# A change to a kernel

A Trainium2 kernel in raw Bass. Each change is traced through the code before it is run; then its result is given, and at the end why.

## The inputs

From the reference program:

~~~python
D_MODEL = 1024
BATCH = 1
SEQ = 1024
DEPTH = 1
CHUNK = 64
HEAD_DIM = 64
ATT_HEADS = (D_MODEL // 2) // HEAD_DIM
ATT_KV_HEADS = ATT_HEADS // 4
ATT_GROUP = ATT_HEADS // ATT_KV_HEADS
WINDOW = 128
WINDOW_CHUNKS = WINDOW // CHUNK
RWKV_HEADS = (D_MODEL // 2) // HEAD_DIM
ATT_WIDTH = ATT_HEADS * HEAD_DIM
KV_WIDTH = ATT_KV_HEADS * HEAD_DIM
RWKV_WIDTH = RWKV_HEADS * HEAD_DIM
MIX_WIDTH = ATT_WIDTH + RWKV_WIDTH
DECAY_LORA = 64
AAA_LORA = 64
GATE_LORA = 128
ATT_PROJ = ATT_WIDTH + 2 * KV_WIDTH
RWKV_PROJ = 3 * RWKV_WIDTH + DECAY_LORA + AAA_LORA + GATE_LORA
IN_PROJ = ATT_PROJ + RWKV_PROJ
ATT_SPLITS = [ATT_WIDTH, ATT_WIDTH + KV_WIDTH]
RWKV_SPLITS = [RWKV_WIDTH, 2 * RWKV_WIDTH, 3 * RWKV_WIDTH,
               3 * RWKV_WIDTH + DECAY_LORA, 3 * RWKV_WIDTH + DECAY_LORA + AAA_LORA]
D_FF = 2816
CONV_WIDTH = 3
NORM_EPS = 1e-6
GN_EPS = HEAD_DIM * 1e-5
kernel_name = "hymba_swa_sink_rwkv7_convglu_sandwich"
_drawn_inputs = setup_inputs
def setup_inputs(seed: int = 0) -> dict:
    key = jax.random.key(seed)
    ks = jax.random.split(key, 24)
    L = DEPTH
    nrm = lambda k, shape, scale: jax.random.normal(k, shape, jnp.float32) * scale
    gain = lambda k, n: 1.0 + nrm(k, (L, n), 0.02)
    return {
        "x": nrm(ks[0], (BATCH, SEQ, D_MODEL), 1.0),
        "norm_mix_pre": gain(ks[1], D_MODEL),
        "w_in": nrm(ks[2], (L, D_MODEL, IN_PROJ), D_MODEL ** -0.5),
        "attn_sinks": nrm(ks[3], (L, ATT_HEADS), 0.5),
        "rwkv_mu": jax.random.uniform(ks[4], (L, RWKV_PROJ), jnp.float32, 0.0, 1.0),
        "rwkv_w0": jax.random.uniform(ks[5], (L, RWKV_WIDTH), jnp.float32, -5.0, 1.0),
        "rwkv_w_w2": nrm(ks[6], (L, DECAY_LORA, RWKV_WIDTH), DECAY_LORA ** -0.5),
        "rwkv_a0": nrm(ks[7], (L, RWKV_WIDTH), 0.1),
        "rwkv_w_a2": nrm(ks[8], (L, AAA_LORA, RWKV_WIDTH), AAA_LORA ** -0.5),
        "rwkv_w_g2": nrm(ks[9], (L, GATE_LORA, RWKV_WIDTH), GATE_LORA ** -0.5),
        "rwkv_k_k": 0.85 + nrm(ks[10], (L, RWKV_WIDTH), 0.05),
        "rwkv_k_a": 1.0 + nrm(ks[11], (L, RWKV_WIDTH), 0.05),
        "rwkv_r_k": nrm(ks[12], (L, RWKV_HEADS, HEAD_DIM), 0.1),
        "rwkv_ln_w": gain(ks[13], RWKV_WIDTH),
        "rwkv_ln_b": nrm(ks[14], (L, RWKV_WIDTH), 0.01),
        "w_out": nrm(ks[15], (L, MIX_WIDTH, D_MODEL), MIX_WIDTH ** -0.5),
        "norm_mix_post": gain(ks[16], D_MODEL),
        "norm_ffn_pre": gain(ks[17], D_MODEL),
        "ffn_w_up": nrm(ks[18], (L, D_MODEL, 2 * D_FF), D_MODEL ** -0.5),
        "ffn_conv_w": nrm(ks[19], (L, CONV_WIDTH, 2 * D_FF), CONV_WIDTH ** -0.5),
        "ffn_conv_b": nrm(ks[20], (L, 2 * D_FF), 0.01),
        "ffn_w_down": nrm(ks[21], (L, D_FF, D_MODEL), D_FF ** -0.5),
        "norm_ffn_post": gain(ks[22], D_MODEL),
    }
def setup_inputs(seed=0):
    import zlib
    import numpy as np
    out = dict(_drawn_inputs(seed))
    spreads = {}
    factors = {'attn_sinks': 3.284,
     'rwkv_ln_w': 3.805,
     'rwkv_ln_b': 7.996,
     'norm_mix_post': 3.477,
     'norm_ffn_pre': 3.439,
     'ffn_conv_b': 6.858,
     'norm_ffn_post': 4.904}
    for name, (base, spread) in spreads.items():
        noise = np.random.default_rng([zlib.crc32(name.encode()), seed]).standard_normal(out[name].shape)
        drawn = base * np.exp(spread * noise) if base else spread * noise
        out[name] = __import__('jax').numpy.asarray(drawn.astype(out[name].dtype))
    for name, factor in factors.items():
        out[name] = (out[name] * factor).astype(out[name].dtype)
    return out
~~~

## The kernel

This version passes the check below. Parts that the changes do not touch are left out, as marked.

~~~python
from contextlib import ExitStack
import numpy as np
import concourse.bass as bass
from concourse import mybir
P = 128
D, SEQ, HALF, FF = 1024, 1024, 512, 2816
HALVES, NT = SEQ // HALF, HALF // P
KT = D // P
CH, HD, HEADS, NP = 64, 64, 8, 4
PJ = FF // P
WIN = 3 * CH
LEVELS = (1, 2, 4, 8, 16, 32)
RAWS, SPLITS = 4, 2
DECAY = float(np.exp(-0.5))
# ... lines 15 to 19 left out
MU, W0, A0, KK_, KA, CW, CB, RK = 0, 14, 18, 22, 26, 30, 30 + 6 * PJ, 30 + 8 * PJ
NPAR = RK + 8
# ... lines 22 to 26 left out
    def after(self, name, it=0):
        return self.base + self.names.index(name) + 1 + it * len(self.names)
    def end(self):
        return self.base + len(self.names) * self.times
    def step(self, name):
        assert self.names[self.at % len(self.names)] == name, (self.names[self.at % len(self.names)], name)
        self.at += 1
        return 1
# ... lines 35 to 37 left out
    vec = ["ms", "rstd", "xs0"] + [n for i in range(NT) for n in ([f"xs{i + 1}"] if i < 3 else []) + [f"lo{i}_0", f"lo{i}_1"]]
# ... lines 39 to 41 left out
def loop_steps(more, gated):
# ... lines 43 to 53 left out
    ready = ["E", "Ei", "Ep", "qs", "kw"]
    act = (["trA", "trV", "trK"] + (["gt"] if gated else []) + tr[1] + tr[2] + ["ex0", "ex1", "ex2", "ex3", "trB"] + (["gsq"] if gated else []) + tr[3]
           + (["gb"] if gated else [])
           + ["ex4", "ex5", "ex6", "ex7", "esink", "PT0"] + tr[4] + (["groot"] if gated else []) + ["PT1"] + tr[5]
           + ["X1", "PT2", "PT3", "TAT", "Ua0", "Ua1"] + (ready if more else []) + ["Ub0", "Ub1", "Y0", "Y"])
    vec = (["RT", "wend", "G0", "G1", "Y1_0", "TT1_0", "Y1_1", "TT1_1", "sb0", "sb1", "MKA0", "mx0", "mx1"]
           + lv[2] + ["sb2"] + tt[2] + ["mx2", "sb3", "mx3", "m", "nm", "sd", "MKA1"] + g0
           + lv[3] + ["MRB0"] + tt[3] + g1 + lv[4] + ["MRB1"] + tt[4] + lv[5] + ["MRK0"] + tt[5] + g2 + ["MRK1", "den", "rden"]
           + lv[6] + tt[6] + (["Lp"] if more else []) + ["bon", "Ha", "PV"]
           + (["AN", "BT", "KT", "Vst"] if more else []) + ["Hb"])
    pool = ["RK", "tab", "Wa"] + (["glw", "glb", "gbv", "gg"] if gated else []) + ["BV", "Wb"] + (["KP", "BP"] if more else [])
    return pe, act, vec, pool
def plan(sems):
    npe, nact, nvec = norm_steps()
    units = [f"u{u}" for u in range(20)]
    shift = [f"{k}{n}" for n in range(4) for k in "bdsc"]
    both = [f"{k}{n}" for n in range(4) for k in "se"]
    first = ["s0", "s1"]
# ... lines 72 to 85 stand in the diff
        "mix_end": (*loop_steps(False, True), 1),
        "gate": (["gp"] + [f"tr_{n}" for n in TURNS],
                 ["gb", "hi_a0", "gsq", "hi_a1"] + first + ["groot"] + [f"hi_{n}" for n in TURNS[2:]],
                 gate_steps(True)[0] + ["lo_a0"] + gate_steps(True)[1] + ["lo_a1"] + gate_steps(True)[2]
                 + [f"lo_{n}" for n in TURNS[2:]],
                 ["kT", "vA", "glw", "glb", "gbv", "gg"], 1),
        "out": (units[:8], [f"s{u}" for u in range(5)] + [f"qa{i}" for i in range(NT)] + ["s5", "s6", "s7"],
                [], units[:8], 1),
        "post": (npe, [f"qb{i}" for i in range(NT)] + ["proot", "sq0", "root0", "sq1", "root1", "hi0_0", "hi0_1",
                       "sq2", "root2", "sq3", "root3"] + [f"hi{i}_{b}" for i in range(1, NT) for b in range(2)],
                 ["ss", "pms", "prstd", "ma0", "mb0", "h0", "ma1", "mb1", "ma2", "mb2", "h2", "ms0", "rstd0", "xs0",
# ... lines 97 to 116 left out
    halves = []
    for hf in range(HALVES):
# ... lines 119 to 131 left out
def build(nc, a, out):
    with ExitStack() as ctx:
# ... lines 134 to 137 left out
        def sb(name, shape, dt=F32, at=None):
            size = int(np.prod(shape[1:])) * 4
            where = cursor[0] if at is None else at
            t = nc.alloc_sbuf_tensor_at("s_" + name, list(shape), dt, offset=where)
            if at is None:
                cursor[0] = where + (size + 31) // 32 * 32
            return t
        bank = [ctx.enter_context(nc.psum_tensor(f"bank{b}", [P, 512], F32)) for b in range(8)]
        par = sb("par", [P, NPAR])
# ... lines 147 to 156 left out
        vA = sb("vA", [P, NT + 1, P])
# ... lines 158 to 169 left out
        rkv = sb("rkv", [P, 3, NT, 512])
        sig = sb("sig", [P, NT, 512])
        L = sb("L", [P, NT, 512])
        av = sb("av", [P, NT, 512])
        kk = sb("kk", [P, NT, 512])
        qT = sb("qT", [P, NT, 512])
        rows_y, rows_a, bv = rkv[:, 0], rkv[:, 2], qT
        sg = sb("sg", [P, HALF])
        spread = sb("spread", [8, NP, P])
# ... lines 179 to 181 left out
        lora = sb("lora", [P, 512])
        wg2 = sb("wg2", [P, 512])
        mid = cursor[0]
        wa = sb("wa", [P, HALF])
        gd = sb("gd", [P, HALF])
        vT = sb("vT", [P, HALF])
        th = sb("th", [HD, HALF])
        shr = [sb(f"shr{n}", [P, 1 + HALF]) for n in range(2)]
        shd = sb("shd", [P, HALF])
        rn = sb("rn", [8, 3, HALF])
        sq = [sb(f"sq{p}", [P, HALF]) for p in range(NP)]
        endB = cursor[0]
        cursor[0] = xhi_at
        pr = sb("pr", [P, HEADS, 2 * P])
# ... lines 196 to 202 stand in the diff
        G, MKA, MRB, MRK = (sb(n, [P, 2, NP, P]) for n in ("G", "MKA", "MRB", "MRK"))
        assert cursor[0] <= xhi_at
        cursor[0] = mid
        At, Kt, Bt, Vt = (sb(n, [P, 512]) for n in ("At", "Kt", "Bt", "Vt"))
        Yb, Tb, Tt = (sb(n, [P, 2, NP, P]) for n in ("Yb", "Tb", "Tt"))
        X1, U, TAT = (sb(n, [P, 512]) for n in ("X1", "U", "TAT"))
        kw = sb("kw", [P, WIN])
# ... lines 210 to 215 stand in the diff
        ghi = sb("ghi", [P, PJ, HALF], F32R)
        glo = sb("glo", [P, PJ, HALF], F32R)
        hres = sb("hres", [P, NT, D])
# ... lines 219 to 225 left out
        jk = nc.alloc_sbuf_tensor_at("s_jk", [P, D], F32, offset=xhi_at + KT * HALF * 4)
# ... lines 227 to 235 left out
        halves, order = plan(sems)
        pe_steps, act_steps, vec_steps, pool_steps = (sems[n] for n in ("pe", "act", "vec", "pool"))
        def after(hf, phase, eng, name, it=0):
            return halves[hf][phase][eng].after(name, it)
# ... lines 240 to 253 left out
            def after(self, name):
                return self.steps.after(name, self.it)
        def begin(e, hf, phase, me):
            steps = halves[hf][phase]
            if hf or phase != "norm":
                e.wait_ge(pe_steps, steps["pe"].base)
                e.wait_ge(act_steps, steps["act"].base)
            e.wait_ge(vec_steps, steps["vec"].base)
            e.wait_ge(pool_steps, steps["pool"].base)
        w1 = a["w_in"].rearrange("(k p) n -> p k n", p=P)
        wo = a["w_out"]
        wu = a["ffn_w_up"].rearrange("(k p) n -> p k n", p=P)
        wd = a["ffn_w_down"].rearrange("(k p) n -> p k n", p=P)
        UNITS = {"rkv": (4, 3), "lora": (4, 1), "q": (4, 1), "out": (8, 1), "up": (4, PJ // 2), "down0": (11, 1), "down1": (11, 1)}
# ... lines 268 to 273 stand in the diff
            for ph, (n, times) in UNITS.items():
                per = [sum(loads(ph, u) for u in range(s, n, RAWS)) for s in range(RAWS)]
                first[hf, ph] = (list(count), per)
                count = [c + p_ * times for c, p_ in zip(count, per)]
        def landed(hf, ph, u, it=0):
# ... lines 279 to 282 left out
        def slot_before(hf, ph, u, it, ring):
# ... lines 284 to 290 left out
            before = stream[stream.index(ph) - 1]
# ... lines 292 to 303 left out
        def split_hi(e, hf, ph, u, it, st, name):
            e.wait_ge(w_in_[u % RAWS], landed(hf, ph, u, it))
            used = slot_before(hf, ph, u, it, SPLITS)
            if used:
                e.wait_ge(pe_steps, after(used[0], used[1], "pe", f"u{used[2]}", used[3]))
            e.activation(whi[u % SPLITS][:], raw[u % RAWS][:], ACT.Copy).then_inc(act_steps, st.step(name))
        def split_lo(e, hf, ph, u, it):
            e.wait_ge(act_steps, hi_done(hf, ph, u, it))
            e.tensor_tensor(wlo[u % SPLITS][:], raw[u % RAWS][:], whi[u % SPLITS][:].bitcast(F32),
                            ALU.subtract).then_inc(pool_steps, halves[hf][ph]["pool"].step(f"u{u}"))
        block = ctx.enter_context(nc.Block())
        @block.sync
        def _(e):
            for dst, src in ((par, "par"), (cst, "cst")):
                e.dma_start(dst[:], a[src]).then_inc(const_in, 16)
            def load(hf, ph, u, it, src, dst=None):
                used = slot_before(hf, ph, u, it, RAWS)
                if used:
                    e.wait_ge(pool_steps, after(used[0], used[1], "pool", f"u{used[2]}", used[3]))
# ... lines 323 to 337 left out
            for hf in range(HALVES):
# ... lines 339 to 344 left out
                before = halves[hf - 1]["last"] if hf else halves[hf]["norm"]
# ... lines 346 to 395 left out
        def _(e):
            e.wait_ge(const_in, 32)
            def turn(hf, ph, name, dst, pieces):
                for n, src in enumerate(pieces):
                    m = e.transpose(dst[:, P * n:P * n + P], src, ident)
                m.then_inc(pe_steps, halves[hf][ph]["pe"].step(name))
# ... lines 402 to 407 left out
            def columns(hf, ph, u, it, dst):
                e.wait_ge(pool_steps, after(hf, ph, "pool", f"u{u}", it))
                hi = whi[u % SPLITS][:].rearrange("p (k n) -> p k n", k=KT)
                lo = wlo[u % SPLITS][:].rearrange("p (k n) -> p k n", k=KT)
                for k in range(KT):
                    e.matmul(dst[:], hi[:, k, :], xhi[:, k, :], start=k == 0, stop=False)
                    e.matmul(dst[:], hi[:, k, :], xlo[:, k, :], start=False, stop=False)
                    m = e.matmul(dst[:], lo[:, k, :], xhi[:, k, :], start=False, stop=k == KT - 1)
                m.then_inc(pe_steps, halves[hf][ph]["pe"].step(f"u{u}"))
            def rows(hf, ph, u, it, lhs_hi, lhs_lo, k0, banks, first_k, last_k):
                e.wait_ge(pool_steps, after(hf, ph, "pool", f"u{u}", it))
# ... lines 419 to 425 left out
                        e.matmul(banks[i][:], lhs_hi[:, k, ts], lo[:, kk_, :], start=False, stop=False)
                        m = e.matmul(banks[i][:], lhs_lo[:, k, ts], hi[:, kk_, :], start=False, stop=k == last_k)
                m.then_inc(pe_steps, halves[hf][ph]["pe"].step(f"u{u}"))
# ... lines 429 to 439 stand in the diff
                    ps = slice(P * p, P * p + P)
                    e.matmul(bank[4][:], lora[0:HD, ps], th[:], start=True, stop=True).then_inc(pe_steps, st.step(f"w{p}"))
# ... lines 442 to 451 stand in the diff
                def rows_of(e_):
                    return slice(HD * e_, HD * e_ + HD)
                def block(x, h):
# ... lines 455 to 633 left out
            for hf in range(HALVES):
                if hf == 0:
                    begin(e, hf, "norm", "pe")
# ... lines 637 to 641 left out
                with e.Fori(0, 3) as g:
                    for u in range(4):
                        if u < 4:
                            e.wait_ge(act_steps, after(hf, "rkv", "act", f"e{u}", g - 1))
                        columns(hf, "rkv", u, g, bank[u])
                e.wait_ge(mix_in, 128 * (hf + 1))
# ... lines 648 to 657 stand in the diff
                    mix_tile(hf, "mix", t)
                mix_tile(hf, "mix_end", NT - 1)
                begin(e, hf, "gate", "pe")
                st = halves[hf]["gate"]["pe"]
                e.matmul(bank[7][:], sg[:, P * (NT - 1):P * NT], wg2[:], start=True, stop=True).then_inc(pe_steps, st.step("gp"))
                for n, name in enumerate(TURNS):
# ... lines 664 to 666 left out
                    if name == "y3":
                        e.wait_ge(pool_steps, after(hf, "gate", "pool", "gg"))
                    turn(hf, "gate", f"tr_{name}", bank[i], [(rows_y if n >= NT else rows_a)[:, i, P * k:P * k + P] for k in range(4)])
                begin(e, hf, "out", "pe")
# ... lines 671 to 692 left out
        def _(e):
            e.wait_ge(const_in, 32)
            def square(hf, ph, i, src, junk=jk):
                if i:
                    e.wait_ge(act_steps, after(hf, ph, "act", f"sq{i - 1}"))
                e.activation(junk[:], src[:, i, :], ACT.Square, accum_out=small[:, i:i + 1]).then_inc(act_steps, halves[hf][ph]["act"].step(f"sq{i}"))
            def root(hf, ph):
                e.wait_ge(vec_steps, after(hf, ph, "vec", "ms"))
                e.activation(small[:, 8:12], small[:, 4:8], ACT.Sqrt).then_inc(act_steps, halves[hf][ph]["act"].step("root"))
            def columns_hi(hf, ph, i):
                for b in range(2):
# ... lines 704 to 711 stand in the diff
                if ph != "prep":
                    e.wait_ge(vec_steps, after(hf, ph, "vec", "wend", it))
                    e.wait_ge(pool_steps, tile_counts(hf, ph, t - 1)[1]("pool", "BP"))
# ... lines 715 to 721 stand in the diff
                st = halves[hf][ph]["act"]
                done, last = tile_counts(hf, ph, t)
                def act(name, dst, src, fn=ACT.Copy, **kw):
                    e.activation(dst, src, fn, **kw).then_inc(act_steps, st.step(name))
                def tile(x):
                    return x[:, bass.ds(t, 1), :].rearrange("p a d -> p (a d)")
# ... lines 728 to 743 left out
                e.wait_ge(pool_steps, last("pool", "BV"))
# ... lines 745 to 785 left out
            for hf in range(HALVES):
# ... lines 787 to 797 left out
                def project(g, last):
                    for n in range(4):
                        if n < 2:
                            split_hi(e, hf, "rkv", n + 2, g, st, f"s{n}")
                        elif last:
                            split_hi(e, hf, "lora", n - 2, 0, st, f"s{n}")
                        else:
                            split_hi(e, hf, "rkv", n - 2, g + 1, st, f"s{n}")
                        e.wait_ge(y_out, 16 * NT * hf) if hf and n == 0 else None
                        e.wait_ge(pe_steps, after(hf, "rkv", "pe", f"u{n}", g))
                        e.wait_ge(vec_steps, after(hf, "rkv", "vec", f"c{n - 2}" if n >= 2 else f"c{n + 2}", g if n >= 2 else g - 1))
                        e.activation(shr[n % 2][:, 1:1 + HALF], bank[n][:], ACT.Copy).then_inc(act_steps, st.step(f"e{n}"))
                with e.Fori(0, 2) as g:
                    project(g, False)
# ... lines 812 to 846 stand in the diff
                    for nm, dst_, off, b in (("w", sig, W0, 4), ("a", av, A0, 5)):
                        e.wait_ge(pe_steps, after(hf, "q", "pe", f"{nm}{p}"))
# ... lines 849 to 858 stand in the diff
                    mix_tile(hf, "mix", t)
                mix_tile(hf, "mix_end", NT - 1)
                begin(e, hf, "gate", "act")
                st = halves[hf]["gate"]["act"]
                def hi(name):
# ... lines 864 to 866 left out
                    e.activation(xhi[:, 4 * b:4 * b + 4, P * i:P * i + P],
                                 bank[i][:].rearrange("p (k n) -> p k n", k=4), ACT.Copy).then_inc(act_steps, st.step(f"hi_{name}"))
                e.wait_ge(pe_steps, after(hf, "gate", "pe", "gp"))
                e.activation(gb[:], bank[7][:], ACT.Copy).then_inc(act_steps, st.step("gb"))
                hi("a0")
                e.wait_ge(vec_steps, after(hf, "gate", "vec", "gyc"))
                e.activation(gsq[:], gyn[:], ACT.Square).then_inc(act_steps, st.step("gsq"))
# ... lines 874 to 881 left out
                for u in range(8):
                    if u == 5:
                        e.wait_ge(pe_steps, after(hf, "out", "pe", "u3"))
                        for i in range(NT):
                            if i:
                                e.wait_ge(act_steps, after(hf, "out", "act", f"qa{i - 1}"))
                            e.activation(pj[:, 0:512], bank[i][:], ACT.Square, accum_out=small[:, 16 + i:17 + i]).then_inc(act_steps, st.step(f"qa{i}"))
# ... lines 889 to 894 left out
                for i in range(NT):
                    if i:
                        e.wait_ge(act_steps, after(hf, "post", "act", f"qb{i - 1}"))
                    e.activation(pj[:, 0:512], bank[4 + i][:], ACT.Square, accum_out=small[:, 20 + i:21 + i]).then_inc(act_steps, st.step(f"qb{i}"))
                e.wait_ge(vec_steps, after(hf, "post", "vec", "pms"))
                e.activation(small[:, 28:32], small[:, 24:28], ACT.Sqrt).then_inc(act_steps, st.step("proot"))
                for i in range(NT):
                    if i == 1:
                        e.wait_ge(pool_steps, after(hf, "post", "pool", "h1"))
                    else:
                        e.wait_ge(vec_steps, after(hf, "post", "vec", f"h{i}"))
                    e.wait_ge(act_steps, after(hf, "post", "act", f"sq{i - 1}" if i else "qb3"))
                    e.activation(pj[:], hres[:, i, :], ACT.Square, accum_out=small[:, i:i + 1]).then_inc(act_steps, st.step(f"sq{i}"))
# ... lines 908 to 934 left out
                for n in range(2):
# ... lines 936 to 955 left out
                    for i in range(2):
                        e.activation(fo[:, i, 512 * n:512 * n + 512], bank[4 + i][:], ACT.Copy).then_inc(act_steps, st.step(f"f{i}"))
# ... lines 958 to 962 left out
        def _(e):
            for n, cell in enumerate((shcar[:], cvcar[:], vA[:, 0, :], H[0][:])):
                e.memset(cell, 0.0).then_inc(sems["vec"], 1)
            e.wait_ge(const_in, 32)
            def rstd(v, hf, ph):
                e.wait_ge(act_steps, after(hf, ph, "act", "sq3"))
                e.tensor_scalar(small[:, 4:8], small[:, 0:4], 1.0 / D, EPS, ALU.mult, ALU.add).then_inc(vec_steps, v.step("ms"))
                e.wait_ge(act_steps, after(hf, ph, "act", "root"))
                e.reciprocal(small[:, 12:16], small[:, 8:12]).then_inc(vec_steps, v.step("rstd"))
                e.wait_ge(vec_steps, v.after("rstd"))
            def columns_lo(v, hf, ph, i):
                for b in range(2):
                    e.wait_ge(act_steps, after(hf, ph, "act", f"hi{i}_{b}"))
                    cols = (slice(None), slice(4 * b, 4 * b + 4), slice(P * i, P * i + P))
                    e.tensor_tensor(xlo[cols], bank[2 * (i % 2) + b][:].rearrange("p (k n) -> p k n", k=4), xhi[cols].bitcast(F32), ALU.subtract).then_inc(vec_steps, v.step(f"lo{i}_{b}"))
            def norm(v, hf, ph, src, dst, gains):
                rstd(v, hf, ph)
                e.wait_ge(gain_in, 16 * gains)
                def scaled(i):
                    e.scalar_tensor_tensor(dst[:, i, :], src[:, i, :], small[:, 12 + i:13 + i], gain[:], ALU.mult, ALU.mult).then_inc(vec_steps, v.step(f"xs{i}"))
# ... lines 983 to 987 left out
            def shift_tile(v, n, copied, mu, car, dst, four=True):
# ... lines 989 to 992 left out
                e.tensor_tensor(shd[:], s[:, 0:HALF], s[:, 1:1 + HALF], ALU.subtract).then_inc(vec_steps, v.step(f"d{n}"))
# ... lines 994 to 996 left out
                    x, y = (z.rearrange("p (t n) -> p t n", t=NT) for z in (x, y))
                e.scalar_tensor_tensor(dst, x, mu, y, ALU.mult, ALU.add).then_inc(vec_steps, v.step(f"s{n}"))
# ... lines 999 to 1011 stand in the diff
            def centre(v, t):
                rows = rows_y[:, bass.ds(t, 1), :].rearrange("p a (h n) -> p (a h) n", h=HEADS)
                e.tensor_reduce(den8[:, 8, :], rows, AX, ALU.add).then_inc(vec_steps, v.step("gsum"))
                e.wait_ge(vec_steps, v.after("gsum"))
                e.tensor_scalar(den8[:, 8, :], den8[:, 8, :], 1.0 / HD, None, ALU.mult).then_inc(vec_steps, v.step("gmean"))
                e.wait_ge(vec_steps, v.after("gmean"))
                e.tensor_tensor(gyn[:].rearrange("p (h n) -> p h n", h=HEADS), rows,
                                den8[:, 8, :].unsqueeze(2).to_broadcast([P, HEADS, HD]), ALU.subtract).then_inc(vec_steps, v.step("gyc"))
            def variance(v, squared):
                e.wait_ge(act_steps, squared)
                e.tensor_reduce(den8[:, 6, :], gsq[:].rearrange("p (h n) -> p h n", h=HEADS), AX, ALU.add).then_inc(vec_steps, v.step("gssq"))
                e.wait_ge(vec_steps, v.after("gssq"))
                e.tensor_scalar(den8[:, 6, :], den8[:, 6, :], 1.0 / HD, GN_EPS, ALU.mult, ALU.add).then_inc(vec_steps, v.step("gvar"))
            def scale(v, root):
                e.wait_ge(act_steps, root)
# ... lines 1027 to 1029 left out
                e.tensor_tensor(g8, g8, den8[:, 8, :].unsqueeze(2).to_broadcast([P, HEADS, HD]), ALU.mult).then_inc(vec_steps, v.step("gyn"))
            def mix_tile(hf, ph, t):
                v = Pass(hf, ph, tile_pass(ph, t))
                done, last = tile_counts(hf, ph, t)
                def tile(x):
                    return x[:, bass.ds(t, 1), :].rearrange("p a d -> p (a d)")
# ... lines 1036 to 1039 left out
                def masked(name, dst, odd, b, mask, src=None):
                    e.wait_ge(pe_steps, done("pe", name))
                    e.tensor_tensor(dst[:, odd], four(b[:]), over(mask), ALU.mult).then_inc(vec_steps, v.step(name))
# ... lines 1043 to 1058 left out
                e.tensor_tensor(RT[:], tile(rkv[:, 0]), E[:], ALU.mult).then_inc(vec_steps, v.step("RT"))
                e.wait_ge(pool_steps, last("pool", "Wb"))
                e.tensor_copy(wend[:].unsqueeze(2), E[:].rearrange("p (c n) -> p c n", c=8)[:, :, CH - 1:CH]).then_inc(vec_steps, v.step("wend"))
# ... lines 1062 to 1113 left out
                for c in range(2):
# ... lines 1115 to 1118 left out
                    e.tensor_tensor(H[1 - c][:], HW[:], b[:, 0:NP * HD].rearrange("p (a n) -> p a n", a=NP), ALU.add).then_inc(vec_steps, v.step("H" + nm))
                    if c == 0:
                        e.wait_ge(pe_steps, done("pe", "PV"))
                        e.wait_ge(vec_steps, v.after("rden"))
                        e.tensor_tensor(rows_a[:, bass.ds(t, 1), :].rearrange("p a (h n) -> p (a h) n", h=HEADS), bank[6][:].rearrange("p (h n) -> p h n", h=HEADS),
                                        den8[:, 0, :].unsqueeze(2).to_broadcast([P, HEADS, CH]), ALU.mult).then_inc(vec_steps, v.step("PV"))
                    if c == 0 and ph != "mix_end":
                        e.wait_ge(pool_steps, last("pool", "BP"))
                        ready(hf, ph, t + 1, 1)
            for hf in range(HALVES):
# ... lines 1129 to 1137 left out
                        shift_tile(v, n, after(hf, "rkv", "act", f"e{n}", g),
                                   par[:, bass.ds(g * 4 + n, 1)], shcar[:, bass.ds(g * 4 + n, 1)],
                                   rkv[:, bass.ds(g, 1), :, P * n:P * n + P].rearrange("p a t n -> p (a t) n"))
# ... lines 1141 to 1143 left out
                    shift_tile(v, n, after(hf, "lora", "act", f"e{n}"), par[:, 12 + n:13 + n],
                               shcar[:, 12 + n:13 + n], dst[:], four=False)
                for p in range(NP):
                    e.tensor_scalar(kk[:, :, P * p:P * p + P], rkv[:, 1, :, P * p:P * p + P], par[:, KK_ + p:KK_ + p + 1], None, ALU.mult).then_inc(vec_steps, v.step(f"kr{p}"))
                v = Pass(hf, "q")
                e.wait_ge(act_steps, after(hf, "q", "act", "root"))
                e.tensor_scalar(rn[:, 1, :], rn[:, 0, :], 1e-12, None, ALU.max).then_inc(vec_steps, v.step("nmax"))
                e.wait_ge(vec_steps, v.after("nmax"))
                e.reciprocal(rn[:, 2, :], rn[:, 1, :]).then_inc(vec_steps, v.step("rn"))
                for p in range(NP):
                    part = (slice(None), slice(None), slice(P * p, P * p + P))
                    k_p = rkv[:, 1, :, P * p:P * p + P]
# ... lines 1156 to 1158 left out
                    e.wait_ge(act_steps, after(hf, "q", "act", f"a_{p}"))
                    e.tensor_scalar(tmp, av[part], 1.0, par[:, KA + p:KA + p + 1], ALU.subtract, ALU.mult).then_inc(vec_steps, v.step(f"t{p}"))
                    e.wait_ge(vec_steps, v.after(f"t{p}"))
                    e.scalar_tensor_tensor(k_p, tmp, 1.0, k_p, ALU.add, ALU.mult).then_inc(vec_steps, v.step(f"k{p}"))
                def scan(v, t):
                    e.tensor_tensor_scan(L[:, t, :], chunks[:], sig[:, t, :], 0.0, ALU.mult, ALU.add).then_inc(vec_steps, v.step(f"scan{t}"))
                e.wait_ge(act_steps, after(hf, "q", "act", "w_3"))
                scan(v, 0)
# ... lines 1167 to 1177 stand in the diff
                mix_tile(hf, "mix_first", 0)
                with e.Fori(1, NT - 1) as t:
                    mix_tile(hf, "mix", t)
                mix_tile(hf, "mix_end", NT - 1)
                begin(e, hf, "gate", "vec")
                v = Pass(hf, "gate")
                def lo(name):
# ... lines 1185 to 1188 left out
                    e.tensor_tensor(xlo[cols], bank[i][:].rearrange("p (k n) -> p k n", k=4), xhi[cols].bitcast(F32), ALU.subtract).then_inc(vec_steps, v.step(f"lo_{name}"))
# ... lines 1190 to 1199 left out
                e.tensor_tensor(small[:, 24:28], small[:, 16:20], small[:, 20:24], ALU.add).then_inc(vec_steps, v.step("ss"))
                e.wait_ge(vec_steps, v.after("ss"))
                e.tensor_scalar(small[:, 24:28], small[:, 24:28], 1.0 / D, EPS, ALU.mult, ALU.add).then_inc(vec_steps, v.step("pms"))
# ... lines 1203 to 1207 left out
                def mixture(i):
                    e.scalar_tensor_tensor(xn[:, i, 0:512], bank[i][:], small[:, 40 + i:41 + i], gain[:, 0:512], ALU.mult, ALU.mult).then_inc(vec_steps, v.step(f"ma{i}"))
                    e.scalar_tensor_tensor(xn[:, i, 512:1024], bank[4 + i][:], small[:, 40 + i:41 + i], gain[:, 512:1024], ALU.mult, ALU.mult).then_inc(vec_steps, v.step(f"mb{i}"))
# ... lines 1211 to 1213 left out
                def normalised(i):
                    e.wait_ge(act_steps, after(hf, "post", "act", f"sq{i}"))
                    e.tensor_scalar(small[:, 4 + i:5 + i], small[:, i:i + 1], 1.0 / D, EPS, ALU.mult, ALU.add).then_inc(vec_steps, v.step(f"ms{i}"))
                    e.wait_ge(act_steps, after(hf, "post", "act", f"root{i}"))
                    e.reciprocal(small[:, 12 + i:13 + i], small[:, 8 + i:9 + i]).then_inc(vec_steps, v.step(f"rstd{i}"))
                    e.wait_ge(vec_steps, v.after(f"rstd{i}"))
                    e.scalar_tensor_tensor(xn[:, i, :], hres[:, i, :], small[:, 12 + i:13 + i], gain2[:], ALU.mult, ALU.mult).then_inc(vec_steps, v.step(f"xs{i}"))
# ... lines 1221 to 1236 left out
                with e.Fori(0, PJ // 2) as g:
                    v = Pass(hf, "up", g)
                    for n in range(2):
# ... lines 1240 to 1255 left out
                        part = ghi[:, bass.ds(g * 2 + n, 1), :].rearrange("p a d -> p (a d)")
# ... lines 1257 to 1276 left out
        def _(e):
# ... lines 1278 to 1282 left out
            def ready(hf, ph, t):
                it = tile_pass(ph, t - 1)
                c8 = lambda x: x[:].rearrange("p (c n) -> p c n", c=8)
                wc = c8(E)[:, :, CH - 1:CH].to_broadcast([P, 8, CH])
                e.wait_ge(vec_steps, after(hf, ph, "vec", "KT", it))
                tt(hf, ph, "KP", c8(KP), c8(KTl), wc, ALU.mult)
                tt(hf, ph, "BP", c8(BP), c8(BT), wc, ALU.mult)
            def gate(hf, ph, t, scaled, gated):
# ... lines 1291 to 1295 left out
                e.wait_ge(pool_steps, steps.after("glw", it))
                tt(hf, ph, "glb", gyn[:], gyn[:], lnb[:], ALU.add)
                e.wait_ge(pool_steps, steps.after("glb", it))
                tt(hf, ph, "gbv", gyn[:], gyn[:], row(bv), ALU.add)
                e.wait_ge(pool_steps, steps.after("gbv", it))
                e.wait_ge(act_steps, gated)
                tt(hf, ph, "gg", row(rows_y), gyn[:], gb[:], ALU.mult)
            def mix_tile(hf, ph, t):
# ... lines 1304 to 1310 left out
                e.tensor_copy(table[:, :, 0:CH], edge[:]).then_inc(pool_steps, halves[hf][ph]["pool"].step("tab"))
# ... lines 1312 to 1319 left out
                tt(hf, ph, "BV", bv[:, bass.ds(t, 1), :].rearrange("p a (h n) -> p (a h) n", h=HEADS), c8(Vt),
                   small[:, 32:40].unsqueeze(2).to_broadcast([P, HEADS, HD]), ALU.mult)
                e.wait_ge(vec_steps, done("vec", "Ha"))
                decayed(1)
                if ph != "mix_end":
                    ready(hf, ph, t + 1)
            for hf in range(HALVES):
                for u in range(4):
                    split_lo(e, hf, "rkv", u, 0)
                with e.Fori(1, 3) as g:
                    for u in range(4):
                        split_lo(e, hf, "rkv", u, g)
# ... lines 1332 to 1342 stand in the diff
                mix_tile(hf, "mix_first", 0)
                with e.Fori(1, NT - 1) as t:
                    mix_tile(hf, "mix", t)
                mix_tile(hf, "mix_end", NT - 1)
                begin(e, hf, "gate", "pool")
                st = halves[hf]["gate"]["pool"]
                e.tensor_copy(kT[:, 0:P], kT[:, HALF:HALF + P]).then_inc(pool_steps, st.step("kT"))
                e.tensor_copy(vA[:, 0, :], vA[:, NT, :]).then_inc(pool_steps, st.step("vA"))
                gate(hf, "gate", NT - 1, after(hf, "gate", "vec", "gyn"), after(hf, "gate", "act", "gb"))
# ... lines 1352 to 1363 left out
def constants():
# ... lines 1365 to 1375 left out
    spread = np.zeros((8, NP, P), f)
# ... lines 1377 to 1390 left out
def kernel(**inputs):
# ... lines 1392 to 1395 left out
    eye, lower, upper, uppeq, levels, ones8, spread, alibi, first, chunks = constants()
# ... lines 1397 to 1404 left out
    par = np.concatenate([tall(x["rwkv_mu"][0]), tall(x["rwkv_w0"][0]), tall(x["rwkv_a0"][0]), tall(x["rwkv_k_k"][0]),
# ... lines 1406 to 1428 left out
~~~

## The check

Each version is built for the chip and then run in the instruction-level simulator with its race detector on. The run must end, and the outputs must be finite and agree with the reference within bounds. A version can fail by a data race, a semaphore race, a deadlock, NaN or inf, wrong values, a read of memory that it has not written, or a refusal by the build. The simulator fills memory that was never written with NaN and refuses most reads of bytes that still belong to an earlier tile. The race detector takes semaphore waits and drains, with what follows from them, as order. Queue order serves between TensorE's matmuls and transposes, except in the row-tile case below; on another engine it does not order a compute instruction's write after an earlier compute instruction's read, whatever the distance. It also counts as data races, when nothing orders them, two engines on one PSUM bank and 32-partition quadrant, reads included; two matmuls from different row tiles of one tiling mode into one bank and quadrant; and two Pool instructions in which different Q7 cores both read or both write the same 16 partitions, the cores being counted from each operand's start partition. A wait on an engine's compute instruction covers its earlier compute instructions. Most reads of SBUF or PSUM bytes last written under another tensor's name are refused, padding included.

## Change 1, to the kernel above

~~~diff
--- before.py
+++ after.py
@@ -72,14 +72,16 @@
     phases = {
         "norm": (npe, nact + first, nvec, [], 1),
         "rkv": (units[:4], both, shift, units[:4], 3),
-        "lora": (units[:4], both, shift[:8] + [f"kr{p}" for p in range(NP)], units[:4], 1),
-        "q": (units[:4] + ["ss", "vt"] + [f"{k}{p}" for p in range(NP) for k in "wa"] + [f"bc{p}" for p in range(NP)],
-              ["s0", "e0", "th", "sg", "s1", "e1", "sq0", "sq1", "e2", "sq2", "sq3", "e3", "root"]
-              + [f"{k}{p}" for p in range(NP) for k in ("w_", "a_")] + ["vt"],
+        "lora": (units[:4], ["s0", "e0", "sq0", "s1", "e1", "sq1", "s2", "e2", "th", "sq2", "s3", "sq3", "e3", "sg"],
+                 shift[:8] + [f"kr{p}" for p in range(NP)], units[:4], 1),
+        "q": (["ss", "w0", "a0", "vt"] + [f"{k}{p}" for p in range(1, NP) for k in "wa"] + [f"bc{p}" for p in range(NP)]
+              + units[:4],
+              ["root", "w_0", "a_0", "vt"] + [f"{k}{p}" for p in range(1, NP) for k in ("w_", "a_")]
+              + ["s0", "e0", "s1", "e1"],
               ["nmax", "rn"] + [f"{k}{p}" for p in range(NP) for k in "tk"] + ["scan0"]
               + [f"{k}{p}" for p in range(NP) for k in ("kn", "b")],
               units[:4] + ["zp"], 1),
-        "prep": ([], ["E", "Ei", "Ep", "qs", "kw"], ["Lp", "AN", "BT", "KT", "Vst", "scan1", "scan2", "scan3"],
+        "prep": ([], ["E", "Ei", "Ep", "e2", "e3", "qs", "kw"], ["Lp", "AN", "BT", "KT", "Vst", "scan1", "scan2", "scan3"],
                  ["KP", "BP"], 1),
         "mix_first": (*loop_steps(True, False), 1),
         "mix": (*loop_steps(True, True), NT - 2),
@@ -196,7 +198,7 @@
         pT = sb("pT", [P, HEADS, 2, P])
         scb = sb("scb", [P, HEADS, WIN])
         qs = sb("qs", [P, NP, P])
-        E, Ei, Ep, Lp = (sb(n, [P, 512]) for n in ("E", "Ei", "Ep", "Lp"))
+        Ep, Lp = (sb(n, [P, 512]) for n in ("Ep", "Lp"))
         assert cursor[0] <= free
         cursor[0] = ring_at
         AN, BT, KTl, RT, Vst, KP, BP, RKp = (sb(n, [P, 512]) for n in ("AN", "BT", "KTl", "RT", "Vst", "KP", "BP", "RKp"))
@@ -210,6 +212,7 @@
         cursor[0] = max(cursor[0], endB)
         gyn, gsq, gb, lnw, lnb = (sb(n, [P, 512]) for n in ("gyn", "gsq", "gb", "lnw", "lnb"))
         gt = sb("gt", [P, P])
+        E, Ei = (sb(n, [P, 512]) for n in ("E", "Ei"))
         endD = cursor[0]
         endD = cursor[0]
         cursor[0] = free
@@ -268,6 +271,7 @@
         def loads(ph, u):
             return 2 if ph == "q" else 1
         ub, yb = (bank[0], bank[3]), (bank[1], bank[4])
+        norms = (bank[6], bank[7], bank[4], bank[5])
         count = [0] * RAWS
         first = {}
         for hf in range(HALVES):
@@ -429,11 +433,10 @@
             def lora_tiles(hf):
                 ph = "q"
                 st = halves[hf][ph]["pe"]
-                e.wait_ge(act_steps, after(hf, ph, "act", "sq3"))
+                e.wait_ge(act_steps, after(hf, "lora", "act", "sq3"))
                 for p in range(NP):
                     m = e.matmul(bank[6][0:8, :], ones8[:, p, :], sq[p][:], start=p == 0, stop=p == NP - 1)
                 m.then_inc(pe_steps, st.step("ss"))
-                turn(hf, ph, "vt", bank[7], [vT[:, P * i:P * i + P] for i in range(NT)])
                 for p in range(NP):
                     if p:
                         e.wait_ge(act_steps, after(hf, ph, "act", f"w_{p - 1}"))
@@ -442,10 +445,14 @@
                     if p:
                         e.wait_ge(act_steps, after(hf, ph, "act", f"a_{p - 1}"))
                     e.matmul(bank[5][:], lora[HD:P, ps], wa[HD:P, :], start=True, stop=True).then_inc(pe_steps, st.step(f"a{p}"))
+                    if p == 0:
+                        e.wait_ge(act_steps, after(hf, "lora", "act", "e3"))
+                        turn(hf, ph, "vt", bank[7], [vT[:, P * i:P * i + P] for i in range(NT)])
                 e.wait_ge(vec_steps, after(hf, ph, "vec", "rn"))
-                e.wait_ge(act_steps, after(hf, ph, "act", "e3"))
                 for p in range(NP):
-                    e.matmul(bank[p][:], spread[:, p, :], rn[:, 2, :], start=True, stop=True).then_inc(pe_steps, st.step(f"bc{p}"))
+                    if p >= 2:
+                        e.wait_ge(act_steps, after(hf, ph, "act", f"{'wa'[p - 2]}_3"))
+                    e.matmul(norms[p][:], spread[:, p, :], rn[:, 2, :], start=True, stop=True).then_inc(pe_steps, st.step(f"bc{p}"))
             def mix_tile(hf, ph, t):
                 st = halves[hf][ph]["pe"]
                 done, last = tile_counts(hf, ph, t)
@@ -648,10 +655,10 @@
                 for u in range(4):
                     e.wait_ge(act_steps, after(hf, "rkv", "act", f"e{u}", 2))
                     columns(hf, "lora", u, 0, bank[u])
+                lora_tiles(hf)
                 for u in range(4):
                     e.wait_ge(act_steps, after(hf, "lora", "act", f"e{u}"))
                     columns(hf, "q", u, 0, bank[u])
-                lora_tiles(hf)
                 begin(e, hf, "mix_first", "pe")
                 mix_tile(hf, "mix_first", 0)
                 with e.Fori(1, NT - 1) as t:
@@ -704,8 +711,9 @@
                     e.wait_ge(pe_steps, after(hf, ph, "pe", f"tr{i}_{b}"))
                     e.activation(xhi[:, 4 * b:4 * b + 4, P * i:P * i + P],
                                  bank[2 * (i % 2) + b][:].rearrange("p (k n) -> p k n", k=4), ACT.Copy).then_inc(act_steps, halves[hf][ph]["act"].step(f"hi{i}_{b}"))
-            def ready(hf, ph, t):
+            def ready(hf, ph, t, between=None):
                 st = halves[hf][ph]["act"]
+                before, shifted = (gyn, gsq) if ph == "prep" else (Lp, Ep)
                 def tile(x):
                     return x[:, bass.ds(t, 1), :].rearrange("p a d -> p (a d)")
                 it = tile_pass(ph, t - 1)
@@ -715,7 +723,9 @@
                 e.activation(E[:], tile(L), ACT.Exp, scale=-DECAY).then_inc(act_steps, st.step("E"))
                 e.activation(Ei[:], tile(L), ACT.Exp, scale=DECAY).then_inc(act_steps, st.step("Ei"))
                 e.wait_ge(vec_steps, after(hf, ph, "vec", "Lp", it))
-                e.activation(Ep[:], Lp[:], ACT.Exp, scale=-DECAY).then_inc(act_steps, st.step("Ep"))
+                e.activation(shifted[:], before[:], ACT.Exp, scale=-DECAY).then_inc(act_steps, st.step("Ep"))
+                if between:
+                    between()
                 e.activation(qs[:], tile(qT).rearrange("p (j n) -> p j n", j=NP), ACT.Copy, scale=HD ** -0.5).then_inc(act_steps, st.step("qs"))
                 e.activation(kw[:], kT[:, bass.ds(t * P + CH, WIN)], ACT.Copy).then_inc(act_steps, st.step("kw"))
             def mix_tile(hf, ph, t):
@@ -812,35 +822,28 @@
                 project(2, True)
                 st = halves[hf]["lora"]["act"]
                 dst = [shr[0][:, 1:1 + HALF], shr[1][:, 1:1 + HALF], kT[:, P:P + HALF], vT[:]]
+                def squares(p):
+                    k_p = rkv[:, 1, :, P * p:P * p + P]
+                    e.activation(sq[p][:].rearrange("p (t n) -> p t n", t=NT), k_p, ACT.Square,
+                                 scale=par[:, KK_ + p:KK_ + p + 1]).then_inc(act_steps, st.step(f"sq{p}"))
                 for n in range(4):
                     if n < 2:
                         split_hi(e, hf, "lora", n + 2, 0, st, f"s{n}")
                         e.wait_ge(vec_steps, after(hf, "rkv", "vec", f"c{n + 2}", 2))
                     else:
                         split_hi(e, hf, "q", n - 2, 0, st, f"s{n}")
+                    if n == 3:
+                        squares(3)
                     e.wait_ge(pe_steps, after(hf, "lora", "pe", f"u{n}"))
                     e.activation(dst[n], bank[n][:], ACT.Copy).then_inc(act_steps, st.step(f"e{n}"))
+                    if n == 2:
+                        e.wait_ge(vec_steps, after(hf, "lora", "vec", "s0"))
+                        e.activation(th[:], wa[0:HD, :], ACT.Tanh).then_inc(act_steps, st.step("th"))
+                    if n < 3:
+                        squares(n)
+                e.wait_ge(vec_steps, after(hf, "lora", "vec", "s1"))
+                e.activation(sg[:], gd[:], ACT.Sigmoid).then_inc(act_steps, st.step("sg"))
                 st = halves[hf]["q"]["act"]
-                def queries(n):
-                    e.wait_ge(pe_steps, after(hf, "q", "pe", f"u{n}"))
-                    e.activation(qT[:, :, P * n:P * n + P], bank[n][:].rearrange("p (t n) -> p t n", t=NT), ACT.Copy).then_inc(act_steps, st.step(f"e{n}"))
-                def squares(p):
-                    k_p = rkv[:, 1, :, P * p:P * p + P]
-                    e.activation(sq[p][:].rearrange("p (t n) -> p t n", t=NT), k_p, ACT.Square,
-                                 scale=par[:, KK_ + p:KK_ + p + 1]).then_inc(act_steps, st.step(f"sq{p}"))
-                split_hi(e, hf, "q", 2, 0, st, "s0")
-                queries(0)
-                e.wait_ge(vec_steps, after(hf, "lora", "vec", "s1"))
-                e.activation(th[:], wa[0:HD, :], ACT.Tanh).then_inc(act_steps, st.step("th"))
-                e.activation(sg[:], gd[:], ACT.Sigmoid).then_inc(act_steps, st.step("sg"))
-                split_hi(e, hf, "q", 3, 0, st, "s1")
-                queries(1)
-                squares(0)
-                squares(1)
-                queries(2)
-                squares(2)
-                squares(3)
-                queries(3)
                 e.wait_ge(pe_steps, after(hf, "q", "pe", "ss"))
                 e.activation(rn[:, 0, :], bank[6][0:8, :], ACT.Sqrt).then_inc(act_steps, st.step("root"))
                 for p in range(NP):
@@ -849,10 +852,20 @@
                         e.activation(dst_[:, :, P * p:P * p + P],
                                      bank[b][:].rearrange("p (t n) -> p t n", t=NT), ACT.Sigmoid,
                                      bias=par[:, off + p:off + p + 1]).then_inc(act_steps, st.step(f"{nm}_{p}"))
-                e.wait_ge(pe_steps, after(hf, "q", "pe", "vt"))
-                e.activation(vA[:, 1:1 + NT, :], bank[7][:].rearrange("p (t n) -> p t n", t=NT), ACT.Copy).then_inc(act_steps, st.step("vt"))
+                    if p == 0:
+                        e.wait_ge(pe_steps, after(hf, "q", "pe", "vt"))
+                        e.activation(vA[:, 1:1 + NT, :], bank[7][:].rearrange("p (t n) -> p t n", t=NT), ACT.Copy).then_inc(act_steps, st.step("vt"))
+                def queries(n, st):
+                    e.wait_ge(pe_steps, after(hf, "q", "pe", f"u{n}"))
+                    e.activation(qT[:, :, P * n:P * n + P], bank[n][:].rearrange("p (t n) -> p t n", t=NT), ACT.Copy).then_inc(act_steps, st.step(f"e{n}"))
+                for n in range(2):
+                    split_hi(e, hf, "q", 2 + n, 0, st, f"s{n}")
+                    queries(n, st)
                 e.wait_ge(vec_steps, after(hf, "q", "vec", "scan0"))
-                ready(hf, "prep", 0)
+                def last_queries():
+                    for n in (2, 3):
+                        queries(n, halves[hf]["prep"]["act"])
+                ready(hf, "prep", 0, last_queries)
                 begin(e, hf, "mix_first", "act")
                 mix_tile(hf, "mix_first", 0)
                 with e.Fori(1, NT - 1) as t:
@@ -999,13 +1012,14 @@
                 e.tensor_copy(car, s[:, HALF:HALF + 1]).then_inc(vec_steps, v.step(f"c{n}"))
             def ready(hf, ph, t, part=2):
                 v = Pass(hf, ph, tile_pass(ph, t - 1))
+                before, shifted = (gyn, gsq) if ph == "prep" else (Lp, Ep)
                 def tile(x):
                     return x[:, bass.ds(t, 1), :].rearrange("p a d -> p (a d)")
                 if part != 1:
-                    e.tensor_tensor(Lp[:], tile(L), tile(sig), ALU.subtract).then_inc(vec_steps, v.step("Lp"))
+                    e.tensor_tensor(before[:], tile(L), tile(sig), ALU.subtract).then_inc(vec_steps, v.step("Lp"))
                 if part != 0:
                     e.wait_ge(act_steps, after(hf, ph, "act", "Ep", v.it))
-                    e.scalar_tensor_tensor(AN[:], tile(kk), -1.0, Ep[:], ALU.mult, ALU.mult).then_inc(vec_steps, v.step("AN"))
+                    e.scalar_tensor_tensor(AN[:], tile(kk), -1.0, shifted[:], ALU.mult, ALU.mult).then_inc(vec_steps, v.step("AN"))
                     e.tensor_tensor(BT[:], tile(av), Ei[:], ALU.mult).then_inc(vec_steps, v.step("BT"))
                     e.tensor_tensor(KTl[:], tile(rkv[:, 1]), Ei[:], ALU.mult).then_inc(vec_steps, v.step("KT"))
                     e.tensor_copy(Vst[:], tile(rkv[:, 2])).then_inc(vec_steps, v.step("Vst"))
@@ -1167,11 +1181,13 @@
                 for p in range(NP):
                     part = (slice(None), slice(None), slice(P * p, P * p + P))
                     e.wait_ge(pe_steps, after(hf, "q", "pe", f"bc{p}"))
-                    e.tensor_tensor(kk[part], kk[part], bank[p][:].rearrange("p (t n) -> p t n", t=NT), ALU.mult).then_inc(vec_steps, v.step(f"kn{p}"))
+                    e.tensor_tensor(kk[part], kk[part], norms[p][:].rearrange("p (t n) -> p t n", t=NT), ALU.mult).then_inc(vec_steps, v.step(f"kn{p}"))
                     e.wait_ge(vec_steps, v.after(f"kn{p}"))
                     e.tensor_tensor(av[part], av[part], kk[part], ALU.mult).then_inc(vec_steps, v.step(f"b{p}"))
-                begin(e, hf, "prep", "vec")
-                ready(hf, "prep", 0)
+                e.wait_ge(vec_steps, v.after("scan0"))
+                ready(hf, "prep", 0, 0)
+                e.wait_ge(pool_steps, after(hf, "q", "pool", "u2"))
+                ready(hf, "prep", 0, 1)
                 for t in range(1, NT):
                     scan(Pass(hf, "prep"), t)
                 begin(e, hf, "mix_first", "vec")
@@ -1332,11 +1348,9 @@
                 for ph in ("lora", "q"):
                     for u in range(4):
                         split_lo(e, hf, ph, u, 0)
-                e.wait_ge(pe_steps, after(hf, "q", "pe", "bc3"))
-                e.wait_ge(vec_steps, after(hf, "q", "vec", "k3"))
+                e.wait_ge(pe_steps, after(hf, "q", "pe", "u3"))
                 st = halves[hf]["q"]["pool"]
                 e.memset(pr[:, :, 0:CH], 0.0).then_inc(pool_steps, st.step("zp"))
-                begin(e, hf, "prep", "pool")
                 ready(hf, "prep", 0)
                 begin(e, hf, "mix_first", "pool")
                 e.wait_ge(mix_in, 128 * (hf + 1))
~~~

### Trace

1. Hunks in order.
- `plan`: squares, `th` and `sg` join act "lora". PE "q" puts lora tiles before units. `e2`, `e3` join act "prep".
- Allocation: `E`, `Ei` move from the xhi/xlo area to after `gt`. `norms` = banks 6, 7, 4, 5.
- PE: `lora_tiles` runs before q columns. `vt` moves after `a0`. bc matmuls use `norms`.
- Act: `ready` takes `between`, and prep uses `gyn`/`gsq` for `Lp`/`Ep`. Squares, tanh and sigmoid come earlier, and queries later.
- Vec: `ready` does the same swap. kn reads `norms`. The prep begin becomes two explicit waits.
- Pool: waits `u3` of PE in place of `bc3`/`k3`, with the prep begin removed.

2. Do the emitted names match the lists?
- Act "lora": n=0 gives s0, e0, sq0; n=1 gives s1, e1, sq1; n=2 gives s2, e2, th, sq2; n=3 gives s3, sq3, e3; then sg. It matches.
- Act "q": root, w_0, a_0, vt, w_1..a_3, s0, e0, s1, e1. It matches.
- Act "prep": E, Ei, Ep, e2, e3, qs, kw. It matches.
- PE "q": ss, w0, a0, vt, w1..a3, bc0..3, u0..3. It matches.
- Vec "prep": Lp, AN, BT, KT, Vst, scans. It matches.
- Names removed from q (`sq*`, `th`, `sg`, `e2`, `e3`) have no printed user left under "q". Left-out lines cannot be checked.

3. Squares early: `sq0` reads `rkv[:, 1]`, written by vec in rkv pass 1. Act has waited for `c{n - 2}` at pass 2, which covers pass 1. The later rewrite `k{p}` waits act `a_{p}`, after every square. Before half 1 the `sq` bytes were last `hres` and the buffers after it, and act waited `y_out` before its first rkv copy `e0` of that half.

4. PE lora tiles wait act lora `sq3`. Act order puts `th` before it, and `th` waited vec lora `s0`. So `th`, `wa[HD:P]` and all four `sq` are ready. `lora` weights are behind `mix_in`, waited before the lora columns. `vt` reads `vT` behind lora `e3`.

5. PSUM banks.
- `ss` is in bank 6, w in bank 4, a in bank 5, vt in bank 7.
- bc0 rewrites bank 6. PE waited vec `rn`, which waited act `root`, the reader.
- bc1 rewrites bank 7. Its reader, act `vt`, precedes `a_2`, and PE waited `a_2` before a3.
- bc2 waits `w_3`, and bc3 waits `'wa'[1]` = `a_3`.
- Are there row-tile conflicts? a3 uses partitions 64..127 and bc3 uses 0..7, both in bank 5. Act `a_3` waited for a3, so a3 is complete.
- q columns write banks 0..3 after lora `e{u}`, while vec reads kn from 4..7. The banks are disjoint. mix_first's PE `begin` waits the vec base, past every kn.

6. Deadlock, traced in order.
- PE ss needs sq3. Act root needs ss, then vec rn. Act w/a follow PE w/a.
- bc needs rn, w_3 and a_3, none of which needs a q unit.
- q u0 and u1 use hi tiles made at lora s2 and s3.
- Act q s0 reuses `whi[0]` after PE q u0, then e0; s1 and e1 follow likewise.
- Act `E` waits scan0, and `Ep` waits `Lp`. Vec `Lp` follows b3, which needs only bc3.
- `e2` and `e3` wait u2 and u3, whose pool halves need s0 and s1, already done.
- Vec AN waits pool u2 and `Ep`. Pool KP waits vec KT, and pool waits PE u3 earlier. No cycle appears.

7. Vec lost its prep begin. Are `kk` and `av` ready for AN and BT? The wait on `scan0` does not reach kn or b. But AN waits act `Ep`, and `Ep` waited vec `Lp`, whose count follows b3. A wait on an engine's compute instruction covers its earlier compute instructions, so kn3, b3 and k3 are ordered. `Lp` itself reads `L` and `sig`: scan0 and w_3 are both waited.

8. xhi/xlo are still read by columns u2 and u3 while prep starts.
- xhi is 8*512*4 = 16384 bytes, and `jk` at that offset suggests xlo follows. pr 8192 + pT 8192 + scb 6144 + qs 2048 puts qs at 22528, and the old E after it at 24576, inside xlo.
- E and Ei now lie past `gt`. Prep's `gyn`/`gsq` start at or after `endB`, clear of `sq`.
- `qs` is written after `e3`, hence after PE u3. `zp` writes `pr` after PE u3.
- `Ep` and `Lp` under their own names are first written in mix_first, after its begin.

9. The ring area: AN at 0, BT 2048, KTl 4096, RT 6144, Vst 8192, KP 10240, BP 12288.
- A weight slot is 8*128*4 = 4096 bytes. If `raw` starts at `ring_at`, AN/BT lie on raw[0], KTl on raw[1], Vst/KP on raw[2] and BP on raw[3].
- Vec waits pool u2, which has read raw[0..2]; act read them before pool did.
- Does Pool's BP write follow its own read of raw[3]? Pool waits PE u3, and PE u3 waited pool u3. This orders it.
- The declaration of `raw` is left out; a ring starting with `whi` would be unsafe. Nothing printed shows that.

10. `kw` starts at mid + 26624, on sq2/sq3 (sq2 is 24640..26688). PE ss has read them; act `root` waited it. Any vec temporary there ends by k3, before the `Lp` that act waited.

11. Pool KP reads `E`'s last columns. It waits vec KT, which waited act Ep, after E. Pool's dropped `k3` wait protected nothing that zp touches.

12. `gyn` and `gsq` are written whole under their names before being read. Mix's own use of them comes after mix_first's begin. `E`/`Ei` reuse in mix is guarded by `wend` and pool `BP`.

13. Space: `E` and `Ei` add 4096 bytes above `gt`. ghi + glo + hres is 106496 bytes from `free`, so the extension may raise the peak. Buffers and checks after `endD` are left out, so no total can be formed.

14. Operands: tanh and sigmoid use SBUF, kn has one PSUM input, and Pool touches no PSUM.

15. Every changed access closes on a printed wait, apart from unseen layout. The riskiest is AN/BT after the removed begin, closed by act's wait on `Lp` before `Ep`. Next are the ring bytes, closed by pool `u2` given raw first. A pass is forecast, with hidden space or aliasing the remaining doubt.

Verdict before the run: it passes the check (chance of passing: 80 in 100).

### Result

The version failed with a data race.

~~~text
RaceCondition: Single-core race (core 0)
READ(s_qT_77) without proper synchronization with prior op WRITE(s_qT_77) which is Activation instruction #67, but this READ is only synchronized with Activation instructions through #66.
Prior Instruction I-6365 : ACT Activation wait:S[pe_steps]>=40 out=[dt.float32@s_qT_77_set+128:[[2048, 128], [512, 4], [1, 128]]] in=[dt.float32@bank1_set:[[512, 128], [1, 512]], 0, 1, 0] func=ActivationFunctionType.Copy  update:S[act_steps]++1
Current Instruction I-6375 : ACT Activation out=[dt.float32@s_qs_100_set:[[512, 128], [1, 512]]] in=[dt.float32@s_qT_77_set:[[2048, 128], [1, 512]], 0, 0.125, 0] func=ActivationFunctionType.Copy  update:S[act_steps]++1
~~~

## Trying a fix

The prior write is the `e1` copy of `queries(1, st)`: source `bank1`, offset 128 in `qT`, and a wait for PE count 40, which is q `u1`. The current read is the `qs` copy in the prep `ready`, which takes all 512 columns of tile 0. Act issues both, and its queue does not order the read. Its last wait, for PE `u3`, leads back through pool `u3` to act `s1`, one step before `e1`, hence 66 against 67. `e2` and `e3` are equally open. The change caused this by moving the queries behind the w/a work and passing `last_queries` as `between`. The repair can supply a wait on act's own count after `e3` and before `qs`. At the end of `last_queries` it covers `e1`, `e2` and `e3` at once, and leaves the mix calls of `ready` alone.

~~~diff
--- before.py
+++ after.py
@@ -866,4 +866,5 @@
                     for n in (2, 3):
                         queries(n, halves[hf]["prep"]["act"])
+                    e.wait_ge(act_steps, after(hf, "prep", "act", "e3"))
                 ready(hf, "prep", 0, last_queries)
                 begin(e, hf, "mix_first", "act")
~~~

The wait for prep `e3` covers every earlier act instruction, so all four column blocks of `qT` are finished before `qs` reads them. It adds no increment, so the counts stay equal, and `e3` needs only PE `u3`, which needs nothing later from act, so no cycle arises. `kw` reads `kT`, already ordered through PE `vt`. The build succeeded, so space seems settled. What remains is a fault hidden behind this one, in the ring bytes or in the second half. Chance of passing: 85 in 100.

The patched version passed the check.

The run confirms that the wait on `e3` supplies the missing order and that no second fault was hidden behind this one in the check; the patched version was not run on a chip. The patch cures the fault and keeps the moved queries and the new `ready` order. `qs` needs all of that wait. `kw`, which reads no part of `qT`, is held behind it too and could be issued ahead of it.

## Why change 1 failed

The deciding rule comes from the check's description: on ScalarE, semaphore waits and drains, with what follows from them, give order, and queue order between a write and a later read does not.

In the passing kernel all four queries came before `root` and `w_3`. VectorE's `scan0` waited for `w_3`, and `ready` followed a wait on `scan0`. That closed the same read.

The chip's outcome is unclear. The Trainium skill's VectorE page says that a same-engine read-after-write is not safe by itself and measures stale reads, but its cases are other pairs. `e1` lies several instructions back. `e3` is adjacent, yet it writes tile 0's columns first.

The trace in hindsight. No step visited the read of `qT` by `qs`. Step 8 looked only at the destination: "`qs` is written after `e3`, hence after PE u3." The wait on PE `u3` does stand in ScalarE's queue ahead of `qs`, but it says nothing of whether the write by `e3` has completed, and the operand `tile(qT)` went untested. Step 6 traced `e2` and `e3` for deadlock only, and step 15's "Every changed access closes on a printed wait" is false.

The printed code was enough. The new act lists put `e0` and `e1` after `a_3`, so the waits on `scan0` and `Lp` reach no further than `a_3`. `last_queries` ends in a ScalarE write, and the next printed line reads the same buffer with no wait on `act_steps`. Elsewhere the code waits on its own engine, as with `sq{i - 1}`.

The byte offsets in steps 8 and 10 recount correctly. Step 9's safety rested on an assumed ring start, as it said. The patched version passed with that layout unchanged, so the check found nothing against it.

To carry over. When a change moves a producer later on the queue that it shares with its reader, on any engine but TensorE, follow each reader's waits back to the exact last instruction covered; a cross-engine wait that used to cover the write may now stop before it.
